# A change to a kernel

A Trainium2 kernel in raw Bass for eight cores. Each change is traced through the code before it is run; then its result is given, and at the end why.

## The inputs

From the reference program:

~~~python
D_MODEL = 1024
BATCH = 8
SEQ = 2048
DEPTH = 4
DEC_BATCH = 128
DEC_SEQ = 4
PAST_LEN = 16384
PAGE_SIZE = 128
EPS = 1e-6
N_A = (DEPTH + 1) // 2
N_B = DEPTH // 2
CHUNK = 128
D_V = 2 * D_MODEL
H_A = 8
HD_A = D_V // H_A
POOL_WINDOWS = (2, 4, 8, 16)
N_POOL_GROUPS = len(POOL_WINDOWS)
GD_B = D_MODEL // N_POOL_GROUPS
POOL_BUF = max(POOL_WINDOWS) - 1
D_FF = 2816
CONV_W = 3
kernel_name = "hybrid_gmlp_pool_convffn_step"
def setup_inputs(seed: int = 0) -> dict:
    key = jax.random.key(seed)
    ks = jax.random.split(key, 20)
    f32 = jnp.float32
    nrm = lambda k, shape, s: jax.random.normal(k, shape, f32) * s
    return {
        "x_prompt": nrm(ks[0], (BATCH, SEQ, D_MODEL), 1.0),
        "x_sample": nrm(ks[1], (DEC_BATCH, DEC_SEQ, D_MODEL), 1.0),
        "state_pool": nrm(ks[2], (N_B, DEC_BATCH, POOL_BUF, D_MODEL), 1.0),
        "state_ffn_conv": nrm(ks[3], (DEPTH, DEC_BATCH, CONV_W - 1, D_FF), 0.5),
        "norm_mix": 1.0 + nrm(ks[4], (DEPTH, D_MODEL), 0.05),
        "norm_ffn": 1.0 + nrm(ks[5], (DEPTH, D_MODEL), 0.05),
        "norm_final": 1.0 + nrm(ks[6], (D_MODEL,), 0.05),
        "w_in_a": nrm(ks[7], (N_A, D_MODEL, 2 * D_V), D_MODEL ** -0.5),
        "g_v_a": 1.0 + nrm(ks[8], (N_A, D_V), 0.05),
        "w_s_a": nrm(ks[9], (N_A, H_A, CHUNK, CHUNK), CHUNK ** -0.5),
        "b_s_a": 1.0 + nrm(ks[10], (N_A, H_A, CHUNK), 0.05),
        "w_out_a": nrm(ks[11], (N_A, D_V, D_MODEL), D_V ** -0.5),
        "w_pool_b": nrm(ks[12], (N_B, N_POOL_GROUPS, GD_B, GD_B), GD_B ** -0.5),
        "scale_b": 1.0 + nrm(ks[13], (N_B, D_MODEL), 0.1),
        "w_gate": nrm(ks[14], (DEPTH, D_MODEL, D_FF), D_MODEL ** -0.5),
        "w_val": nrm(ks[15], (DEPTH, D_MODEL, D_FF), D_MODEL ** -0.5),
        "conv_w": nrm(ks[16], (DEPTH, CONV_W, D_FF), CONV_W ** -0.5),
        "conv_b": nrm(ks[17], (DEPTH, D_FF), 0.01),
        "w_down": nrm(ks[18], (DEPTH, D_FF, D_MODEL), D_FF ** -0.5),
    }
~~~

## The kernel

This version passes the check below. Parts that the changes do not touch are left out, as marked.

~~~python
import numpy as np
from contextlib import ExitStack
import concourse.bass as bass
import concourse.mybir as mybir
from concourse.bass_utils import run_bass_kernel_spmd
F32 = mybir.dt.float32
BF16 = mybir.dt.bfloat16
I32 = mybir.dt.int32
AF = mybir.ActivationFunctionType
ALU = mybir.AluOpType
N_CORES = 8
D = 1024
# ... lines 13 to 15 left out
SEQ = 2048
NSEQ = 16
NG = 2
NP = 1024
NS = 32
NT = NP + NS
TB = [0, 384, 768, 1056]
TW = [384, 384, 288]
KC = 8
FC = 22
# ... lines 26 to 35 left out
def cols(tt):
    return slice(TB[tt], TB[tt + 1])
# ... lines 38 to 45 left out
class Plan:
# ... lines 47 to 49 left out
        self.num = {}
        self.ready = {}
# ... lines 52 to 65 left out
    def up(self, sig, key=None, by=1):
        self.value[sig] = self.value.get(sig, 0) + by
        self.num[sig, key] = self.value[sig]
        return sig, self.value[sig]
    def job(self, name, cost=0.0, **f):
        j = Job(name, f)
        self.jobs.append(j)
        self.clock += cost
        return j
    def at(self, t, fn):
        self.later.append((t, self.nlater, fn))
        self.nlater += 1
        self.later.sort(key=lambda x: (x[0], x[1]))
    def after(self, d, fn):
        self.at(self.clock + d, fn)
# ... lines 81 to 107 left out
        self.stream.append(dict(key=key, name=name, idx=idx, c0=c0, cw=cw, nk=nk, nb=nk * cw * 2))
# ... lines 109 to 120 left out
            u["sem"] = f"d_ring{self.pos % NRS}"
# ... lines 122 to 139 left out
def make_plan():
    p = Plan()
    up, after, at = p.up, p.after, p.at
    stg_free = [None, None, None]
    for g in range(NG):
        for l in range(DEPTH):
            j = l // 2
            if l % 2 == 0:
                for u in range(4):
                    p.unit(("U", g, l, u), "w_in_a", j, u * 512, 512, KC)
                for u in range(4):
                    p.unit(("V", g, l, u), "w_in_a", j, DV + u * 512, 512, KC)
                for q in range(4):
                    p.unit(("O", g, l, q), "w_out_a", j, q * 256, 256, EC)
            else:
                p.unit(("P", g, l), "w_pool_b", j, 0, 256, KC)
            for u in range(6):
                cw = min(512, DFF - u * 512)
                p.unit(("G", g, l, u), "w_gate", l, u * 512, cw, KC)
                p.unit(("A", g, l, u), "w_val", l, u * 512, cw, KC)
            for dc in range(KC):
                p.unit(("D", g, l, dc), "w_down", l, dc * 128, 128, FC)
    def load_x(g, c):
        buf, k = ("xq", c - 3) if g == 0 and 3 <= c < 6 else ("xs", c % 3)
        p.job("load_x", g=g, c=c, buf=buf, k=k)
        up(f"d_{buf}{k}", (g, c), 16)
    def x_in(g, c, alone=False):
        j = p.job("x_in", 1.15, g=g, c=c, alone=alone)
        up("xt", (g, c))
        p.give(j, p.oldest_pair())
        if alone:
            up("xsq", (g, c))
            return j
        up("xTb", (g, c))
# ... lines 174 to 179 stand in the diff
        p.given_back(j.banks, p.ready["xT", j["g"], j["c"]])
    def y_turn(g, c, sid):
        k = c % 3
        free = stg_free[k] if g + 1 < NG else None
        j = p.job("y_turn", 1.0, g=g, c=c, sid=sid, free=free, k0=0)
        up("yt", (g, c))
        p.give(j, p.oldest_pair())
        y_leave(g, c, j)
# ... lines 188 to 196 left out
    def y_last(sid, stats):
# ... lines 198 to 204 left out
        for j in lo:
            p.held.difference_update(j.banks)
            hi = p.job("y_turn", 0.1, g=NG - 1, c=j["c"], sid=sid, free=None, k0=KC - 1)
            hi.banks = j.banks
            up("yt", (NG - 1, j["c"]))
            y_leave(NG - 1, j["c"], hi)
        y_turn(NG - 1, 8, sid)
    def tok_stats(sid, tt, toks, groups, own):
        j = p.job("tok_stats", 0.15 * len(toks), sid=sid, tt=tt, toks=toks, groups=groups, own=own)
        up("tok", (sid, tt))
# ... lines 215 to 217 left out
            up("yrs", (sid, tt))
            return
        p.given_back(j.banks, up("tokin", (sid, tt)))
        up("nws", (sid, tt))
    def norm_steps(sid, to, tt, gidx, dcs, done, of_x=False):
# ... lines 223 to 229 stand in the diff
            up("ssq", (sid, tt))
            box.append(b)
        def s2():
            p.job("rstd", sid=sid, tt=tt, bank=box[0])
            p.held.remove(box[0])
            p.given_back(box, up("ln", (sid, tt)))
            up("rstd", (sid, tt))
        def s3(i):
            p.job("hn", sid=sid, to=to, tt=tt, gidx=gidx, k0=2 * i, of_x=sid[1] if of_x else None)
            up("hn", (to, 2 * i, tt))
            p.ready[to, tt] = up("hn", (to, 2 * i + 1, tt))
# ... lines 241 to 243 left out
    def x_norm(g, to, tt):
        return ("x", g), to, tt, 0, range(KC)
    def x_done(to, tt):
        return lambda: p.tags.add(("h", to, tt))
    def std_norm(sid, to, tt, gidx, d0, dcs, done, of_x=False):
        s1, s2, s3 = norm_steps(sid, to, tt, gidx, dcs, done, of_x)
        after(d0, s1)
        after(d0 + 1.5, s2)
        for i in range(3):
            after(d0 + 3.8 + 1.6 * i, lambda i=i: s3(i))
        after(d0 + 8.6, lambda: s3(3))
    def residual(sid, dc, tt, sq, pl=None):
        up("res", (sid, dc, tt))
        if sq and 2 <= dc < 7:
            up("fold", (sid, dc - 1, tt))
        if sq:
            up("sq", (sid, dc, tt))
        if sq == "last":
            up("yg", (sid, dc, tt))
        if sq == "pool":
            up("xg", (sid, dc, tt))
    def pool_tile(g, l, sid, tt, done):
# ... lines 266 to 269 left out
        def stats():
            toks = [(i, c * 128, span(c)[1]) for i, c in enumerate(chunks)]
            if tt == 2:
                toks.append((3, NP - 15, 47))
            tok_stats(sid, tt, toks, [(128, 0, 3)] if tt < 2 else [(128, 0, 2), (NS, 2, 3), (47, 3, 4)], False)
            if tt == 2:
                p.job("h47", sid=sid, l=l)
                up("h47", sid)
# ... lines 278 to 282 left out
        def hist():
# ... lines 284 to 286 left out
            if tt == 1:
                jb = p.job("hist", 0.4, sid=sid)
                up("hist", sid)
                p.give(jb, [p.oldest()])
                p.given_back(jb.banks, up("pmB", sid))
            if tt == 2:
                after(6.0, rows)
        def rows():
            jb = p.job("rows", 1.7, g=g, j=j, sid=sid, free=stg_free[1])
            up("rows", sid)
# ... lines 297 to 299 left out
        def o(q):
            for ec in (2 * q, 2 * q + 1):
                jb = p.job("po", 0.3, g=g, j=j, l=l, sid=sid, psid=psid, ec=ec, tt=tt)
                up("po", (sid, ec, tt))
                p.give(jb, [p.oldest()])
                p.given_back(jb.banks, up("res", (psid, ec, tt)))
                up("sq", (psid, ec, tt))
            if q == 3 and tt == 2:
                p.release(("P", g, l), ("po", p.num["po", (sid, 7, 2)]))
# ... lines 309 to 311 left out
            if q == 3:
                std_norm(psid, sid + 1, tt, 4 + l, 2.0, range(KC), done)
        after(2.5, stats)
        for i, (c, h) in enumerate([(c, h) for h in range(2) for c in chunks]):
            after(8.0 + 1.0 * i, lambda c=c, h=h: z(c, h))
        after(13.1, hist)
        for q in range(4):
            after(16.0 + 1.8 * q, lambda q=q: o(q))
    def tile_done(g, l, sid, tt, nxt):
        done = lambda: p.tags.add(("h", sid + 1, tt))
        if nxt == "final":
            cs = range(3 * tt, 3 * tt + 3)
            stats = lambda: tok_stats(sid, tt, [(i, c * 128, span(c)[1]) for i, c in enumerate(cs)], [(128, 0, 3)] if tt < 2 else [(128, 0, 2), (NS, 2, 3)], True)
            if g + 1 == NG and tt == 2:
                after(0.0, lambda: y_last(sid, stats))
# ... lines 327 to 339 stand in the diff
                for i in range(4):
                    after(21.5 + 1.4 * i, lambda i=i: s3(i))
            else:
                for c in cs:
                    after(1.3 + 2.0 * (c % 3), lambda c=c: y_turn(g, c, sid))
# ... lines 345 to 351 left out
    def conv_load(g, l):
        p.job("conv_load", g=g, l=l, n=ncv[0])
# ... lines 354 to 361 left out
    def conv_out(g, l, sid):
        free = [(f"d_cout{ci}", p.value.get(f"d_cout{ci}", 0)) for ci in range(3)]
        j = p.job("conv_out", 0.7, g=g, l=l, sid=sid, free=free)
# ... lines 365 to 375 left out
    def pvd_turn():
        j = p.job("pvd_turn", 0.0)
# ... lines 378 to 412 left out
    def gmlp(g, l, sid):
# ... lines 414 to 490 left out
        def stat_samp():
            jb = p.job("stat_samp", 0.3, sid=sid)
            up("samp", sid)
# ... lines 494 to 503 left out
        after(2.4, stat_samp)
        after(5.0, lambda: s_part(7))
        after(14.0, s_last)
        after(9.5, v_out)
        after(3.0, lambda: conv_load(g, l))
        after(20.0, conv_turn)
        for half in range(2):
            for tt in range(3):
                for dc in range(4 * half, 4 * half + 4):
# ... lines 513 to 515 left out
                    jb = p.job("o", TW[tt] / 150.0, u=u, sid=sid, dc=dc, tt=tt)
# ... lines 517 to 519 left out
                    p.given_back(jb.banks, ("res", p.num["res", (sid, dc, tt)]))
# ... lines 521 to 525 left out
    def ffn(g, l, sid, nxt):
        if l % 2:
            steps = [(fc, tt) for us in ((0, 1), (2,), (3,), (4,), (5,)) for tt in range(3) for u in us for fc in range(4 * u, min(4 * u + 4, FC))]
        else:
            steps = [(fc, tt) for tts in ((0, 1), (2,)) for u in (0, 1) for tt in tts for fc in range(4 * u, 4 * u + 4)]
            steps += [(fc, tt) for u in range(2, 6) for tt in range(3) for fc in range(4 * u, min(4 * u + 4, FC))]
        vbank = {}
        if nxt == "final":
            def ahead():
# ... lines 535 to 542 stand in the diff
            p.require(("h", sid, tt))
            ug, ua = p.ensure(("G", g, l, fc // 4)), p.ensure(("A", g, l, fc // 4))
            gb = p.oldest()
            p.held.add(gb)
            ab = p.oldest()
            p.held.add(ab)
            vbank[i] = ab
            jb = p.job("gate", (TW[tt] + (2 if tt else 0)) / 300.0, u=ug, g=g, l=l, sid=sid, i=i, fc=fc, tt=tt)
# ... lines 551 to 553 left out
            jv = p.job("val", TW[tt] / 300.0, u=ua, sid=sid, i=i, fc=fc, tt=tt)
            s = up("val", (sid, i))
            p.give(jv, [ab])
            if tt == 2 and (fc % 4 == 3 or fc == FC - 1):
# ... lines 558 to 563 left out
        def prod(i):
# ... lines 565 to 568 left out
            p.num["mTt", (sid, tt)] = p.num["mT", (sid, i)]
# ... lines 570 to 578 left out
        after(4.0, lambda: conv_out(g, l, sid))
        if g == NG - 1:
            after(12.0, lambda: prompt_out(l, sid))
        if nxt == "pool":
            after(6.0, lambda: conv_load(g, l + 1))
            after(30.0, conv_turn)
        if nxt == "final":
            p.job("warm", sid=sid)
            up("warm", sid)
        sq = {"final": "fin" if g + 1 < NG else "last", "std": "std", "pool": "pool"}[nxt]
# ... lines 589 to 591 left out
        for dc, tt in order:
# ... lines 593 to 664 left out
    sid = 0
# ... lines 666 to 674 left out
def build_program():
# ... lines 676 to 680 left out
    x_prompt = din("x_prompt", [SEQ, D])
    x_sample = din("x_sample", [NSEQ * 4, D])
# ... lines 683 to 711 left out
    num, ready = plan.num, plan.ready
    def at(sig, key=None):
        return sig, num[sig, key]
    es = ExitStack()
    with es:
# ... lines 717 to 721 left out
        def alloc(name, shape, dt, off=None):
            nb = int(np.prod(shape[1:])) * (4 if dt in (F32, I32) else 2)
            if off is None:
                off = cursor[0]
                cursor[0] = al(off + nb)
            assert off + nb <= base + ARENA_BYTES, (name, off + nb - base, ARENA_BYTES)
            return nc.alloc_sbuf_tensor_at(name, list(shape), dt, offset=off), off, al(off + nb)
        xT, _, _ = alloc("xT", [128, KC, NT], F32)
        ring, _, _ = alloc("ring", [128, RING // 2], BF16)
        ident, _, _ = alloc("ident", [128, 128], F32)
        maskT, _, _ = alloc("maskT", [128, 128], F32)
        onesb, _, _ = alloc("onesb", [128, 128], BF16)
        epsb, _, _ = alloc("epsb", [128, 1], F32)
        pvd, _, _ = alloc("pvd", [128, KC, 12], F32)
        pvf, _, _ = alloc("pvf", [128, FC, 16], F32)
        msmf, _, _ = alloc("msmf", [128, 8, 32], F32)
        msmp, _, _ = alloc("msmp", [128, 8, 32], BF16)
        brow, _, _ = alloc("brow", [128, 2, 8, 32], BF16)
        browM, _, _ = alloc("browM", [128, 2, 512], BF16)
        band, _, _ = alloc("band", [128, 4, BANDW], BF16)
        zl, _, _ = alloc("zl", [128, 2, D], BF16)
        convhist, _, _ = alloc("convhist", [128, DEPTH, FC, 2], F32)
        rstd, _, _ = alloc("rstd", [128, NT], F32)
        stg, _, _ = alloc("stg", [128, 2, D], F32)
        vstat, _, _ = alloc("vstat", [128, 4, 4], F32)
        nwt, _, _ = alloc("nwt", [128, 2], F32)
        ASb, o_ASb, _ = alloc("ASb", [128, FC, 8, 6], F32)
        ysx, _, _ = alloc("ysx", [128, D], F32, o_ASb)
        cin, _, _ = alloc("cin", [128, 3, 128], F32)
        cout, _, _ = alloc("cout", [128, 3, 128], F32)
        junk, _, _ = alloc("junk", [128, 1024], BF16)
        nws, _, _ = alloc("nws", [128, 3, 4], F32)
        hB, _, e_hB = alloc("hB", [128, KC, NT], BF16, cursor[0])
        UB, _, e_UB = alloc("UB", [128, EC, NT], BF16, e_hB)
        gvb, _, e_gvb = alloc("gvb", [128, DV], F32, e_UB)
        wsf, _, e_wsf = alloc("wsf", [128, 8, 128], F32, e_gvb)
        wsp, _, e_wsp = alloc("wsp", [128, 2, 8 * 128], BF16, e_wsf)
        vsb, _, e_vsb = alloc("vsb", [128, DV], F32, e_wsp)
        vb, _, e_vb = alloc("vb", [128, 2, DV], BF16, e_vsb)
        sel, _, e_sel = alloc("sel", [128, 4, 32], F32, e_vb)
        gvs, _, _ = alloc("gvs", [128, 512], F32, e_sel)
        mT, _, e_mT = alloc("mT", [128, FC, NT], BF16, e_hB)
        cb, _, e_cb = alloc("cb", [128, 4, 384], F32, e_mT)
        cst, _, _ = alloc("cst", [128, FC * 16], F32, e_mT)
        sqb, _, e_sqb = alloc("sqb", [128, 2, KC, 384], BF16, e_cb)
        h47, _, e_h47 = alloc("h47", [128, KC, 47], F32, e_sqb)
# ... lines 768 to 773 stand in the diff
        def sq_of(tt, kc, own):
            if own:
                return hB[:, kc, cols(tt)]
            if tt == 2 and kc < 2:
                return sqx[:, kc, :]
# ... lines 779 to 784 stand in the diff
                return xs[0:n, c % 3, :]
            return ysx[0:n, :] if c % 3 == 2 else stg[0:n, c % 3, :]
        psum = es.enter_context(nc.psum_tensor("psum", [128, 4096], F32))
        def bank(b, c0=0, c1=512):
            return psum[:, b * 512 + c0: b * 512 + c1]
        def pair(b, n=1024):
            return psum[:, b * 512:b * 512 + n]
        sem = {s: es.enter_context(nc.semaphore("s_" + s)) for s in plan.value}
# ... lines 793 to 798 left out
            def wait_ge(self, sig, value):
                if self.seen.get(sig, 0) < value:
                    self.h.wait_ge(sem[sig], value)
                    self.seen[sig] = value
# ... lines 803 to 807 left out
        def tensor_program():
# ... lines 809 to 813 left out
            def x_in(j):
                g, c = j["g"], j["c"]
                n = span(c)[1]
                name, k = xs_slot(g, c)
                pe.wait_ge(*at(f"d_{name}{k}", (g, c)))
                pe.wait_ge(*at("d_ident"))
                bank_free(j)
                pv = pair(j.banks[0]).rearrange("p (k c) -> p k c", c=128)
                for kc in range(KC):
                    i = tr(pv[:, kc, 0:n], xbuf[name][0:n, k, kc * 128:(kc + 1) * 128], ident[0:n, 0:n])
                i.then_inc(sem["xt"], 1)
            def y_turn(j):
                g, c = j["g"], j["c"]
                col0, n = span(c)
                if g + 1 < NG:
                    pe.wait_ge(*at("res", (j["sid"], 7, c // 3)))
                else:
                    pe.wait_ge(*at("yg", (j["sid"], 7, c // 3)))
                bank_free(j)
                pv = pair(j.banks[0])
                for kc in range(j["k0"], KC):
                    i = tr(pv[0:n, kc * 128:(kc + 1) * 128], xT[:, kc, col0:col0 + n], ident[:])
                i.then_inc(sem["yt"], 1)
            def y_lo(j):
                c = j["c"]
                col0, n = span(c)
                pe.wait_ge(*at("yg", (j["sid"], KC - 2, c // 3)))
# ... lines 841 to 844 left out
            def tok_stats(j):
# ... lines 846 to 848 left out
                pe.wait_ge(*at("sq", (sid, 7, tt)))
# ... lines 850 to 854 left out
                ins.then_inc(sem["tok"], 1)
            def ssq(j):
# ... lines 857 to 860 left out
                pe.wait_ge(*j["src"])
# ... lines 862 to 865 left out
            def pvd_turn(j):
# ... lines 867 to 888 left out
            def conv_out(j):
# ... lines 890 to 894 left out
            def prompt_out(j):
                pe.wait_ge("mT", num["mTt", (j["sid"], 2)])
# ... lines 897 to 907 left out
            def u(j):
                tt, ec = j["tt"], j["ec"]
                w = wview(j["u"])
                pe.wait_ge(*ready[j["sid"], tt])
# ... lines 912 to 917 left out
            def v(j):
                c, h = j["c"], j["h"]
                col0, n = span(c)
                pe.wait_ge(*ready[j["sid"], c // 3])
# ... lines 922 to 929 left out
            def v_samp(j):
                pe.wait_ge(*ready[j["sid"], 2])
# ... lines 932 to 937 left out
            def stat_samp(j):
# ... lines 939 to 943 left out
                i.then_inc(sem["samp"], 1)
# ... lines 945 to 979 left out
            def gate(j):
# ... lines 981 to 984 left out
                pe.wait_ge(*ready[j["sid"], tt])
# ... lines 986 to 999 left out
            def d_lo(j):
                dc, tt = j["dc"], j["tt"]
                w = wview(j["u"])
                pe.wait_ge("mT", num["mTt", (j["sid"], tt)])
# ... lines 1004 to 1007 left out
            def d(j):
                dc, tt = j["dc"], j["tt"]
                w = wview(j["u"])
                pe.wait_ge("mT", num["mTt", (j["sid"], tt)])
# ... lines 1012 to 1020 left out
            def z(j):
# ... lines 1022 to 1028 left out
                for q in range(2):
                    for cc in range(2):
                        kc = 4 * h + 2 * q + cc
                        i = mm(bank(j.banks[0], q * 256, (q + 1) * 256)[0:n, :], lhsT=hB[:, kc, col0:col0 + n], rhs=w[:, kc, :], start=(cc == 0), stop=(cc == 1))
                i.then_inc(sem["z"], 1)
            def hist(j):
# ... lines 1035 to 1040 left out
                i.then_inc(sem["hist"], 1)
            def rows(j):
                pe.wait_ge(*at("h47", j["sid"]))
                bank_free(j)
                b = j.banks[0]
                for kc in range(KC):
                    i = tr(psum[0:47, b * 512 + kc * 128:b * 512 + (kc + 1) * 128], h47[:, kc, :], ident[:])
                i.then_inc(sem["rows"], 1)
            def po(j):
                g, jj, ec, tt, sid = j["g"], j["j"], j["ec"], j["tt"], j["sid"]
                wpv = wview(plan.units["P", g, j["l"]])
                gi, c0 = ec // 2, 3 * tt
                mms = []
                if tt > 0:
                    mms.append((0, 16, z_rows(c0 - 1, ec), band[:, gi, 128:144]))
                elif g > 0:
                    pe.wait_ge(*at("zl", jj))
                    mms.append((0, 16, zl[:, jj, ec * 128:(ec + 1) * 128], band[:, gi, 128:144]))
                for c in range(c0, min(c0 + 3, 8)):
                    wd = 144 if (c < c0 + 2 and c < 7) else 128
                    b0 = 144 if (g == 0 and c == 0) else 0
                    mms.append(((c - c0) * 128, wd, z_rows(c, ec), band[:, gi, b0:b0 + wd]))
                    if b0:
                        mms.append((0, 16, z_rows(c, ec), band[:, gi, 288:304]))
                if tt == 2:
                    pe.wait_ge(*at("pmB", sid))
                    mms.append((256, NS, z_rows(8, ec), band[0:NS, gi, 336:336 + NS]))
                    for cc in range(2):
                        mms.append((256, NS, wpv[:, 2 * gi + cc, (ec % 2) * 128:(ec % 2 + 1) * 128], pmB[:, 2 * gi + cc, :]))
                pe.wait_ge(*at("d_band"))
                pe.wait_ge(*at("zc", (sid, c0 + 2, ec // 4)))
# ... lines 1072 to 1074 left out
                i.then_inc(sem["po"], 1)
            work = dict(x_in=x_in, y_turn=y_turn, y_lo=y_lo, tok_stats=tok_stats, ssq=ssq, pvd_turn=pvd_turn, pvf_turn=pvf_turn, conv_turn=conv_turn,
                        conv_out=conv_out, prompt_out=prompt_out, ws_turn=ws_turn, u=u, v=v, v_samp=v_samp, stat_samp=stat_samp, s=s, o=o, gate=gate, val=val,
                        d_lo=d_lo, d=d, z=z, hist=hist, rows=rows, po=po)
            for j in plan.jobs:
                if j.name in work:
                    work[j.name](j)
        def scalar_program():
# ... lines 1083 to 1087 left out
            def ident_load(j):
                nc.scalar.dma_start(out=ident[:], in_=c_ident).then_inc(sem["d_ident"], 16)
            def x_in(j):
                g, c = j["g"], j["c"]
                col0, n = span(c)
                a.wait_ge(*at("xt", (g, c)))
                pv = pair(j.banks[0]).rearrange("p (k c) -> p k c", c=128)
                if j["alone"]:
                    act(out=hB[:, :, col0:col0 + n], in_=pv[:, :, 0:n], func=AF.Square).then_inc(sem["xsq"], 1)
                    return
# ... lines 1098 to 1103 stand in the diff
                pv = pair(j.banks[0]).rearrange("p (k c) -> p k c", c=128)
                act(out=xT[:, :, col0:col0 + n], in_=pv[:, :, 0:n], func=AF.Copy).then_inc(sem["xTa"], 1)
            def warm(j):
                a.wait_ge(*at("ones", 1))
                act(out=nwt[:, 0:1], in_=epsb[:, 0:1], func=AF.Ln).then_inc(sem["warm"], 1)
            def tok_stats(j):
# ... lines 1110 to 1115 left out
                a.wait_ge(*at("tok", (sid, tt)))
# ... lines 1117 to 1123 left out
            def y_turn(j):
                g, c = j["g"], j["c"]
                n = span(c)[1]
                if g + 1 < NG:
                    return
                if c >= 3:
                    a.wait_ge(*at(f"d_y{c % 3}", (g, c - 3)))
                a.wait_ge(*at("yt", (g, c)))
                a.wait_ge(*at("yrs", (j["sid"], c // 3)))
                act(out=y_slot(g, c)[:, 512:D], in_=bank(j.banks[1])[0:n, :], func=AF.Copy, scale=nws[0:n, 2, c % 3:c % 3 + 1]).then_inc(sem["youtb"], 1)
            def rstd_(j):
# ... lines 1135 to 1137 left out
                act(out=rstd[:, cols(tt)], in_=bank(j["bank"], 0, TW[tt]), func=AF.Ln, bias=epsb[:, 0:1], scale=1.0 / D).then_inc(sem["ln"], 1)
                a.wait_ge(*at("ln", (sid, tt)))
                act(out=rstd[:, cols(tt)], in_=rstd[:, cols(tt)], func=AF.Exp, scale=-0.5).then_inc(sem["rstd"], 1)
            def square(sid, dc, tt, out):
                a.wait_ge(*at("res", (sid, dc, tt)))
                act(out=out, in_=xT[:, dc, cols(tt)], func=AF.Square).then_inc(sem["sq"], 1)
            def o(j):
                square(j["sid"], j["dc"], j["tt"], hB[:, j["dc"], cols(j["tt"])])
            def d(j):
                sid, dc, tt, sq = j["sid"], j["dc"], j["tt"], j["sq"]
                if sq in ("std", "fin", "last"):
                    square(sid, dc, tt, hB[:, dc, cols(tt)])
                    if sq == "last":
                        act(out=xT[:, dc, cols(tt)], in_=xT[:, dc, cols(tt)], func=AF.Copy, scale=pvd[:, dc, 8:9]).then_inc(sem["yg"], 1)
                elif sq == "pool":
                    if tt == 2 and dc >= 2:
                        a.wait_ge(*at("tok", (sid, 0)))
                    square(sid, dc, tt, sq_of(tt, dc, False))
                    a.wait_ge(*at("pvd"))
                    act(out=hB[:, dc, cols(tt)], in_=xT[:, dc, cols(tt)], func=AF.Copy, scale=pvd[:, dc, j["l"] + 1:j["l"] + 2]).then_inc(sem["xg"], 1)
            def po(j):
                square(j["psid"], j["ec"], j["tt"], hB[:, j["ec"], cols(j["tt"])])
            def z(j):
                sid, tt, c, h = j["sid"], j["tt"], j["c"], j["h"]
                col0, n = span(c)
                if c == 8:
                    out = mT[0:NS, 18 + 2 * h:20 + 2 * h, 768:1024]
                    inn = bank(j.banks[0])[0:NS, :].rearrange("p (a b) -> p a b", b=256)
# ... lines 1166 to 1171 left out
            def hist(j):
                a.wait_ge(*at("hist", j["sid"]))
                act(out=pmB[:, :, :], in_=bank(j.banks[0], 0, KC * NS).rearrange("p (k c) -> p k c", c=NS), func=AF.Copy).then_inc(sem["pmB"], 1)
            def rows(j):
# ... lines 1176 to 1178 left out
                a.wait_ge(*at("rows", sid))
# ... lines 1180 to 1183 left out
            def conv_turn(j):
# ... lines 1185 to 1187 left out
                act(out=ASb[:, :, :, 0:2], in_=bank(j.banks[0], 0, FC * 16).rearrange("p (f s r) -> p f s r", s=8, r=2), func=AF.Copy).then_inc(sem["as0"], 1)
            def conv_out(j):
# ... lines 1190 to 1194 left out
            def prompt_out(j):
                a.wait_ge(*j["free"])
                a.wait_ge(*at("pro", j["sid"]))
                act(out=cout[0:2 * FC, 0, :], in_=bank(j.banks[0], 0, 128)[0:2 * FC, :], func=AF.Copy).then_inc(sem["proc"], 1)
            def bias_rows(j):
# ... lines 1200 to 1203 left out
                        act(out=browM[32 * n:32 * n + 1, jj, :].rearrange("o (h r i) -> o h r i", r=2, i=128),
                            in_=stg[32 * n:32 * n + 1, 0, jj * 256:(jj + 1) * 256].rearrange("o (h i) -> o h i", i=128).unsqueeze(2).broadcast_to([1, 2, 2, 128]), func=AF.Copy)
                    for n in range(4):
                        i = act(out=brow[32 * n:32 * n + 1, jj, :, :].rearrange("o h (s i) -> o h s i", i=4),
                                in_=stg[32 * n:32 * n + 1, 0, 512 + 32 * jj:544 + 32 * jj].rearrange("o (h i) -> o h i", i=4).unsqueeze(2).broadcast_to([1, 8, 8, 4]), func=AF.Copy)
# ... lines 1209 to 1214 stand in the diff
                sid, c, h = j["sid"], j["c"], j["h"]
                n = span(c)[1]
                hs = slice(h * 1024, (h + 1) * 1024)
                if c > 0:
                    a.wait_ge(*at("vb", (sid, c - 1, h)))
# ... lines 1220 to 1224 left out
                act(out=junk[0:n, :], in_=vsb[0:n, hs], func=AF.Square, scale=DV ** -0.5, accum_out=vstat[0:n, c % 2, h:h + 1]).then_inc(sem["vsq"], 1)
# ... lines 1226 to 1232 left out
            def v_samp(j):
# ... lines 1234 to 1240 left out
                act(out=junk[:, 0:512], in_=vsb[:, 0:512], func=AF.Square, scale=DV ** -0.5, accum_out=vstat[:, 0, 0:1]).then_inc(sem["vsq"], 1)
            def conv(j):
                sid, i, fc, tt, l, g, b = j["sid"], j["i"], j["fc"], j["tt"], j["l"], j["g"], j["bank"]
                nt, cu = TW[tt], i % 4
                npr = nt if tt < 2 else NP - TB[2]
                if ("fold", (sid - 1, 5, 2)) in num:
# ... lines 1247 to 1258 left out
            def prod(j):
                sid, i, tt = j["sid"], j["i"], j["tt"]
                nt, cu = TW[tt], i % 4
                a.wait_ge(*at("conv", (sid, i)))
                act(out=cb[:, cu, 0:nt], in_=cb[:, cu, 0:nt], func=AF.Silu).then_inc(sem["silu"], 1)
            def cst_(j):
                sid = j["sid"]
                a.wait_ge(*at("cb", (sid, 65)))
# ... lines 1267 to 1273 stand in the diff
                if j.name == "z":
                    last_z[0] = num["zc", (j["sid"], j["c"], j["h"])]
                if j.name in work:
                    work[j.name](j)
        def vector_program():
# ... lines 1279 to 1311 left out
            def x_in(j):
                if j["alone"]:
                    return
                g, c = j["g"], j["c"]
                col0, n = span(c)
                v.wait_ge(*at("xt", (g, c)))
                pv = pair(j.banks[0]).rearrange("p (k c) -> p k c", c=128)
# ... lines 1319 to 1324 stand in the diff
                v.wait_ge(*at("yt", (g, c)))
                v.wait_ge(*at("yrs", (j["sid"], c // 3)))
                if j["free"]:
                    v.wait_ge(*j["free"])
                if g + 1 < NG and c % 3 == 2:
                    v.wait_ge(*at("cst", j["sid"]))
                if g + 1 == NG:
                    if c >= 3:
                        v.wait_ge(*at(f"d_y{c % 3}", (g, c - 3)))
                    ts_(out=y_slot(g, c)[:, 0:512], in0=bank(j.banks[0])[0:n, :], scalar1=nws[0:n, 2, c % 3:c % 3 + 1], scalar2=None, op0=ALU.mult).then_inc(sem["yout"], 1)
                    return
                v.wait_ge(*at("d_gfin", g))
                stt(out=y_slot(g, c), in0=pair(j.banks[0])[0:n, :], scalar=nws[0:n, 2, c % 3:c % 3 + 1], in1=gfin[0:n, :], op0=ALU.mult, op1=ALU.mult).then_inc(sem["yout"], 1)
            def tok_stats(j):
# ... lines 1339 to 1344 left out
                v.wait_ge(*at("tok", (sid, tt)))
# ... lines 1346 to 1350 left out
            def hn(j):
                tt, to = j["tt"], j["to"]
                v.wait_ge(*at("pvd"))
                if j["of_x"] is not None:
                    for c in range(3 * tt, 3 * tt + 3):
                        v.wait_ge(*ready["xT", j["of_x"], c])
                v.wait_ge(*at("rstd", (j["sid"], tt)))
                for kc in (j["k0"], j["k0"] + 1):
                    stt(out=hB[:, kc, cols(tt)], in0=xT[:, kc, cols(tt)], scalar=pvd[:, kc, j["gidx"]:j["gidx"] + 1], in1=rstd[:, cols(tt)],
                        op0=ALU.mult, op1=ALU.mult).then_inc(sem["hn"], 1)
            def add(sid, dc, tt, b):
                tt_(out=xT[:, dc, cols(tt)], in0=bank(b, 0, TW[tt]), in1=xT[:, dc, cols(tt)], op=ALU.add).then_inc(sem["res"], 1)
            def fold(sid, dc, tt, where):
                acc = fold_acc(tt)
                mine = sq_of(tt, dc, where)
                v.wait_ge(*at("sq", (sid, dc, tt)))
# ... lines 1367 to 1378 left out
            def d(j):
                sid, dc, tt, sq = j["sid"], j["dc"], j["tt"], j["sq"]
# ... lines 1381 to 1384 left out
            def h47_(j):
                T0 = NP - 15
                v.wait_ge(*at("res", (j["sid"], 7, 2)))
                tt_(out=h47[:, :, :], in0=xT[:, :, T0:NT], in1=pvd[:, :, j["l"]:j["l"] + 1].broadcast_to([128, KC, 47]), op=ALU.mult).then_inc(sem["h47"], 1)
            def po(j):
                ec, tt, jj = j["ec"], j["tt"], j["j"]
                v.wait_ge(*at("po", (j["sid"], ec, tt)))
                stt(out=xT[:, ec, cols(tt)], in0=bank(j.banks[0], 0, TW[tt]), scalar=pvd[:, ec, 9 + jj:10 + jj], in1=xT[:, ec, cols(tt)],
                    op0=ALU.mult, op1=ALU.add).then_inc(sem["res"], 1)
            def pvd_turn(j):
# ... lines 1395 to 1440 left out
            def stat_samp(j):
                sid = j["sid"]
                v.wait_ge(*at("samp", sid))
# ... lines 1444 to 1454 left out
            def s(j):
# ... lines 1456 to 1461 left out
                else:
                    s_in = psum[:, DV:2 * DV].rearrange("p (u x) -> p u x", x=512)[:, :, 0:4 * NS].rearrange("p u (q t) -> p u q t", t=NS)
                    uv = UB[:, :, col0:col0 + n].rearrange("p (u q) t -> p u q t", q=4)
                tt_(out=uv, in0=s_in, in1=uv, op=ALU.mult).then_inc(sem["su"], 1)
            def conv(j):
                sid, i, fc, tt, l, b = j["sid"], j["i"], j["fc"], j["tt"], j["l"], j["bank"]
                nt, cu = TW[tt], i % 4
                npr = nt if tt < 2 else NP - TB[2]
# ... lines 1470 to 1481 left out
                stt(out=cv, in0=ASb[:, fc, :, 0:4], scalar=w[0], in1=cv, op0=ALU.mult, op1=ALU.add)
                cp(out=convhist[:, l, fc, :], in_=bank(b, npr, npr + 2)).then_inc(sem["conv"], 1)
            def prod(j):
                sid, i, fc, tt = j["sid"], j["i"], j["fc"], j["tt"]
                nt, cu = TW[tt], i % 4
# ... lines 1487 to 1493 stand in the diff
                if j.name in work:
                    work[j.name](j)
        def gpsimd_program():
            q = Engine(nc.gpsimd)
            dma = nc.gpsimd.dma_start
# ... lines 1499 to 1501 left out
            def wload(j):
# ... lines 1503 to 1505 left out
                elif u["key"] == ("U", 0, 0, 1):
                    q.wait_ge(*at("rstd", (("x", 0), 0)))
# ... lines 1508 to 1511 left out
                src = weights[u["name"]][u["idx"]].rearrange("(k p) f -> p k f", p=128)[:, :, u["c0"]:u["c0"] + u["cw"]]
                dma(out=wview(u), in_=src).then_inc(sem[u["sem"]], 16)
            def hist_load(j):
                sq0 = j["g"] * 8
                q.wait_ge(*at("d", (j["sid"], 7, 0)))
                dma(out=mT[0:120, 18:22, 0:256], in_=state_pool[j["j"], sq0 * 15:(sq0 + 8) * 15, :].rearrange("r (a b) -> r a b", b=256)).then_inc(sem["d_hist"], 16)
# ... lines 1518 to 1520 left out
            def band_load(j):
                dma(out=band[:], in_=c_band.rearrange("p (a b) -> p a b", b=BANDW)).then_inc(sem["d_band"], 16)
            work = dict(start=start, wload=wload, hist_load=hist_load, setup_pool=setup_pool, band_load=band_load)
            for j in plan.jobs:
                if j.name in work:
                    work[j.name](j)
        def sync_program():
            sp = Engine(nc.sync)
            dma = nc.sync.dma_start
            def x_rows(g, c):
                return x_prompt[g * NP + c * 128:g * NP + (c + 1) * 128, :] if c < 8 else x_sample[g * NS:(g + 1) * NS, :]
            def load_x(j):
                g, c, k = j["g"], j["c"], j["k"]
                if g == 0 and c >= 6:
                    sp.wait_ge(*plan.units["U", 0, 0, 0]["landed"])
                    sp.wait_ge(*at("xt", (0, c - 6)))
                elif g > 0 and c < 3:
                    sp.wait_ge(*at("tok", (4, 2)))
# ... lines 1539 to 1544 stand in the diff
            def y_turn(j):
                g, c = j["g"], j["c"]
                n = span(c)[1]
                dst = y_prompt[g * NP + c * 128:g * NP + c * 128 + 128, :] if c < 8 else y_sample[g * NS:(g + 1) * NS, :]
                sp.wait_ge(*at("yout", (g, c)))
                if g + 1 < NG:
                    dma(out=dst, in_=y_slot(g, c)).then_inc(sem[f"d_ys{c % 3}"], 16)
                else:
                    sp.wait_ge(*at("youtb", (g, c)))
                    dma(out=dst, in_=y_slot(g, c)).then_inc(sem[f"d_y{c % 3}"], 16)
            def rows(j):
                jj, sq0 = j["j"], j["g"] * 8
                sp.wait_ge(*at("rowc", j["sid"]))
                dma(out=pool_sample[jj].rearrange("(s r) d -> s r d", r=15)[sq0:sq0 + 8, 11:15, :], in_=stg[15:47, 1, :]).then_inc(sem["d_rows"], 16)
                if j["g"] == NG - 1:
                    dma(out=pool_prompt[jj, :, :], in_=stg[0:15, 1, :]).then_inc(sem["d_rows"], 16)
            def conv_load(j):
                r0, n = j["g"] * 16, j["n"]
                if n > 0:
                    sp.wait_ge(*at("cvt", n - 1))
                else:
                    sp.wait_ge(*at("pvf_t"))
                for ci, f0, nf in BLOCKS:
                    dma(out=cin[0:nf * 16, ci, :], in_=state_ffn[j["l"], r0:r0 + 16, f0 * 128:(f0 + nf) * 128].rearrange("r (f c) -> f r c", c=128)).then_inc(sem[f"d_cin{ci}"], 16)
            def conv_out(j):
                r0 = j["g"] * 16
                sp.wait_ge(*at("cout", j["sid"]))
                for ci, f0, nf in BLOCKS:
                    dma(out=conv_sample[j["l"], r0:r0 + 16, f0 * 128:(f0 + nf) * 128].rearrange("r (f c) -> f r c", c=128), in_=cout[0:nf * 16, ci, :]).then_inc(sem[f"d_cout{ci}"], 16)
            def prompt_out(j):
                sp.wait_ge(*at("proc", j["sid"]))
                dma(out=conv_prompt[j["l"], :, :].rearrange("r (f c) -> f r c", c=128), in_=cout[0:2 * FC, 0, :]).then_inc(sem["d_cout0"], 16)
            def pvf_load(j):
                for ci, f0, nf in BLOCKS:
                    dma(out=cin[0:12 * nf, ci, :], in_=conv_w[:, f0 * 128:(f0 + nf) * 128].rearrange("r (f c) -> r f c", c=128)).then_inc(sem[f"d_cin{ci}"], 16)
                    dma(out=cin[12 * nf:16 * nf, ci, :], in_=conv_b[:, f0 * 128:(f0 + nf) * 128].rearrange("r (f c) -> r f c", c=128)).then_inc(sem[f"d_cvb{ci}"], 16)
            def carry(j):
                sp.wait_ge(*at("v", (0, 2, 1)))
                for jj in range(2):
                    dma(out=pool_sample[jj].rearrange("(s r) d -> s r d", r=15)[:, 0:11, :],
                        in_=state_pool[jj].rearrange("(s r) d -> s r d", r=15)[:, 4:15, :]).then_inc(sem["d_carry"], 16)
            def bias_load(j):
                for n in range(4):
                    dma(out=stg[32 * n:32 * n + 1, 0, 0:512].rearrange("o (j x) -> o j x", x=256), in_=b_s_a[:, n * 256:(n + 1) * 256].unsqueeze(0)).then_inc(sem[f"d_bias{n}"], 16)
                for n in range(4):
                    dma(out=stg[32 * n:32 * n + 1, 0, 512:576].rearrange("o (j h i) -> o j h i", h=8, i=4),
                        in_=b_s_a.rearrange("j (h i) -> j h i", i=128)[:, :, 0:4].unsqueeze(0)).then_inc(sem[f"d_bias{4 + n}"], 16)
            def mask_load(j):
                dma(out=maskT[:], in_=c_maskT).then_inc(sem["d_mask"], 16)
            def gvb_load(j):
                sid = j["sid"]
                if sid == 6 or sid == 0:
                    sp.wait_ge(*at("xt", (0, 5)))
                if sid > 0:
                    sp.wait_ge(*at("d", (sid - 1, 7, 2)))
                dma(out=gvb[:], in_=g_v_a[j["j"]].partition_broadcast(128)).then_inc(sem["d_gvb"], 16)
            def gvs_load(j):
                sp.wait_ge(*at("v", (j["sid"], 1, 1)))
                for u in range(4):
                    dma(out=gvs[32 * u:32 * u + 32, :], in_=g_v_a[j["j"], u * 512:(u + 1) * 512].partition_broadcast(32)).then_inc(sem["d_gvs"], 16)
            def ws_load(j):
                sp.wait_ge(*j["free"])
                dma(out=stg[:, 1, :].rearrange("p (h j) -> p h j", j=128), in_=w_s_a[j["j"]].rearrange("h i j -> i h j")).then_inc(sem["d_ws"], 16)
            def msm_load(j):
                sid = j["sid"]
                sp.wait_ge(*at("msm0"))
                if ("msmp", sid - 3) in num:
                    sp.wait_ge(*at("msmp", sid - 3))
                sp.wait_ge(*at("wsf", (sid, 1)))
                for s in range(8):
                    dma(out=msmf[4 * s:4 * s + 4, :, 4 * s:4 * s + 4], in_=wsf[0:4, :, 0:4]).then_inc(sem["d_msm"], 16)
            def v_out(j):
                sr0 = j["g"] * NS
                sp.wait_ge(*at("vout", j["sid"]))
                for u in range(4):
                    dma(out=gmlp_v[j["j"], sr0:sr0 + NS, u * 512:(u + 1) * 512], in_=stg[32 * u:32 * u + 32, 0, 0:512]).then_inc(sem["d_vout"], 16)
            def gfin_load(j):
# ... lines 1622 to 1628 stand in the diff
                if j.name in work:
                    work[j.name](j)
            for s, total in plan.value.items():
                if s.startswith("d_"):
                    sp.wait_ge(s, total)
# ... lines 1634 to 1661 left out
def make_in_maps(inputs, n_cores=N_CORES):
# ... lines 1663 to 1675 left out
    xp = f(inputs["x_prompt"]); xs = f(inputs["x_sample"])
    sp = f(inputs["state_pool"]); sf = f(inputs["state_ffn_conv"])
# ... lines 1678 to 1701 left out
~~~

## The check

Each version is built for the chip and then run in the instruction-level simulator with its race detector on. The run must end, and the outputs must be finite and agree with the reference within bounds. A version can fail by a data race, a semaphore race, a deadlock, NaN or inf, wrong values, a read of memory that it has not written, or a refusal by the build. The simulator fills memory that was never written with NaN and refuses most reads of bytes that still belong to an earlier tile.

## Change 1, to the kernel above

~~~diff
--- before.py
+++ after.py
@@ -174,6 +174,18 @@
         up("xsqa", (g, c))
         p.ready["xT", g, c] = up("xT", (g, c))
         p.given_back(j.banks, p.ready["xT", g, c], up("xsq", (g, c)))
+    def load_xb(tt):
+        p.job("load_xb", tt=tt)
+        up(f"d_xb{tt}", None, (768, 768, 576)[tt])
+    def x_blk(to, tt):
+        p.job("x_blk", tt=tt)
+        for kc in range(KC):
+            s = up("xblk", (tt, kc))
+        for c in range(3 * tt, 3 * tt + 3):
+            p.ready["xT", 1, c] = s
+        for kc in range(KC):
+            up("xbsq", (tt, kc))
+        p.num["xsq", (1, 3 * tt + 2)] = p.num["xbsq", (tt, KC - 1)]
     def x_copy(j):
         p.job("x_copy", g=j["g"], c=j["c"]).banks = j.banks
         p.ready["xT", j["g"], j["c"]] = up("xTa", (j["g"], j["c"]))
@@ -223,7 +235,7 @@
         box = []
         def s1():
             j = p.job("ssq", 0.16 * len(dcs), sid=sid, tt=tt, dcs=dcs,
-                      src=("xsq", p.num["xsq", (sid[1], 3 * tt + 2)]) if of_x else ("sq", p.num["sq", (sid, 7, tt)]))
+                      src=("xsq" if sid[1] == 0 else "xbsq", p.num["xsq", (sid[1], 3 * tt + 2)]) if of_x else ("sq", p.num["sq", (sid, 7, tt)]))
             b = p.oldest()
             p.held.add(b)
             p.give(j, [b])
@@ -327,13 +339,15 @@
                 return
             after(2.4 if g + 1 < NG else 1.2, stats)
             if g + 1 < NG:
-                def change(c):
-                    y_turn(g, c, sid)
-                    x_in(g + 1, c)
-                    if c < 6:
-                        load_x(g + 1, c + 3)
+                if tt == 0:
+                    load_xb(1)
+                def swap():
+                    x_blk(sid + 1, tt)
+                    if tt == 0:
+                        load_xb(2)
                 for c in cs:
-                    after((3.4 if tt < 2 else 5.0) + 4.6 * (c % 3), lambda c=c: change(c))
+                    after((3.4 if tt < 2 else 5.0) + 2.8 * (c % 3), lambda c=c: y_turn(g, c, sid))
+                after(11.0, swap)
                 s1, s2, s3 = norm_steps(*x_norm(g + 1, sid + 1, tt), x_done(sid + 1, tt), True)
                 after(18.0, s1)
                 after(19.5, s2)
@@ -535,8 +549,7 @@
                 if g + 1 < NG:
                     p.job("gfin_load", g=g, sid=sid)
                     up("d_gfin", g, 16)
-                    for c in range(3):
-                        load_x(g + 1, c)
+                    load_xb(0)
             after(30.0, ahead)
         def gate(i):
             fc, tt = steps[i]
@@ -768,6 +781,8 @@
         pmB, _, e_pmB = alloc("pmB", [128, KC, NS], BF16, e_h47)
         sqx, _, _ = alloc("sqx", [128, 2, 288], BF16, e_pmB)
         xs, _, e_xs = alloc("xs", [128, 3, D], F32, e_cb)
+        xl, _, _ = alloc("xl", [128, KC, 384], F32, e_cb)
+        mTf, _, _ = alloc("mTf", [128, FC, NT // 2], F32, e_hB)
         xq, _, _ = alloc("xq", [128, 3, D], F32, e_UB)
         gfin, _, _ = alloc("gfin", [128, D], F32, e_xs)
         xbuf = {"xs": xs, "xq": xq}
@@ -779,6 +794,10 @@
             return sqb[:, tt % 2, kc, 0:TW[tt]]
         def fold_acc(tt):
             return cb[:, 1 + tt, 0:TW[tt]]
+        def x_land(tt, kc):
+            if tt == 1:
+                return mTf[:, 6 + 2 * kc:8 + 2 * kc, 0:192]
+            return xl[:, kc, 0:TW[tt]]
         def y_slot(g, c):
             n = span(c)[1]
             if g + 1 == NG:
@@ -1098,6 +1117,11 @@
                 act(out=hB[:, 0:4, col0:col0 + n], in_=pv[:, 0:4, 0:n], func=AF.Square).then_inc(sem["xsqa"], 1)
                 a.wait_ge(*at("xTb", (g, c)))
                 act(out=hB[:, 4:8, col0:col0 + n], in_=pv[:, 4:8, 0:n], func=AF.Square).then_inc(sem["xsq"], 1)
+            def x_blk(j):
+                tt = j["tt"]
+                for kc in range(KC):
+                    a.wait_ge(*at("xblk", (tt, kc)))
+                    act(out=hB[:, kc, cols(tt)], in_=xT[:, kc, cols(tt)], func=AF.Square).then_inc(sem["xbsq"], 1)
             def x_copy(j):
                 g, c = j["g"], j["c"]
                 col0, n = span(c)
@@ -1209,6 +1233,8 @@
                 i.then_inc(sem["brow"], 1)
             def u(j):
                 tt, ec = j["tt"], j["ec"]
+                if j["sid"] == 6 and tt == 0 and ec >= 6:
+                    a.wait_ge(*at("xblk", (1, KC - 1)))
                 a.wait_ge(*at("u", (j["sid"], ec, tt)))
                 act(out=UB[:, ec, cols(tt)], in_=bank(j.banks[0], 0, TW[tt]), func=AF.Gelu_apprx_tanh).then_inc(sem["gelu"], 1)
             def v(j):
@@ -1267,7 +1293,7 @@
                 a.wait_ge(*at("mT", (sid, 64)))
                 act(out=cst[:, :].rearrange("p (f s r) -> p f s r", s=8, r=2), in_=ASb[:, :, :, 4:6], func=AF.Copy).then_inc(sem["cst"], 1)
             last_z = [0]
-            work = dict(warm=warm, ident_load=ident_load, x_in=x_in, x_copy=x_copy, tok_stats=tok_stats, y_turn=y_turn, rstd=rstd_, o=o, d=d, po=po, z=z, hist=hist, rows=rows,
+            work = dict(warm=warm, ident_load=ident_load, x_in=x_in, x_blk=x_blk, x_copy=x_copy, tok_stats=tok_stats, y_turn=y_turn, rstd=rstd_, o=o, d=d, po=po, z=z, hist=hist, rows=rows,
                         zl=zl_copy, conv_turn=conv_turn, conv_out=conv_out, prompt_out=prompt_out, bias_rows=bias_rows, u=u, v=v, wsp=wsp_, v_samp=v_samp,
                         conv=conv, prod=prod, cst=cst_)
             for j in plan.jobs:
@@ -1319,6 +1345,15 @@
                 cp(out=xT[:, 4:8, col0:col0 + n], in_=pv[:, 4:8, 0:n]).then_inc(sem["xTb"], 1)
                 v.wait_ge(*at("xsqa", (g, c)))
                 cp(out=xT[:, 0:4, col0:col0 + n], in_=pv[:, 0:4, 0:n]).then_inc(sem["xT"], 1)
+            def x_blk(j):
+                tt = j["tt"]
+                v.wait_ge(*at(f"d_xb{tt}"))
+                v.wait_ge(*at("yt", (0, 3 * tt + 2)))
+                for kc in range(KC):
+                    out = xT[:, kc, cols(tt)]
+                    if tt == 1:
+                        out = out.rearrange("p (h x) -> p h x", x=192)
+                    nc.vector.transpose(out=out, in_=x_land(tt, kc)).then_inc(sem["xblk"], 1)
             def y_turn(j):
                 g, c = j["g"], j["c"]
                 n = span(c)[1]
@@ -1487,7 +1522,7 @@
                 v.wait_ge(*at("val", (sid, i)))
                 v.wait_ge(*at("silu", (sid, i)))
                 tt_(out=mT[:, fc, cols(tt)], in0=cb[:, cu, 0:nt], in1=bank(j["bank"], 0, nt), op=ALU.mult).then_inc(sem["mT"], 1)
-            work = dict(x_in=x_in, y_turn=y_turn, tok_stats=tok_stats, hn=hn, o=o, d=d, h47=h47_, po=po, pvd_turn=pvd_turn,
+            work = dict(x_in=x_in, x_blk=x_blk, y_turn=y_turn, tok_stats=tok_stats, hn=hn, o=o, d=d, h47=h47_, po=po, pvd_turn=pvd_turn,
                         pvf_turn=pvf_turn, ws_turn=ws_turn, sel=sel_, spread=spread, vb=vb_, vstat=vstat_, vb_samp=vb_samp, stat_samp=stat_samp, v_out=v_out,
                         s=s, conv=conv, prod=prod)
             for j in plan.jobs:
@@ -1539,6 +1574,20 @@
                 elif g > 0:
                     sp.wait_ge(*at("xt", (g, c - 3)))
                 dma(out=xbuf[j["buf"]][0:span(c)[1], k, :], in_=x_rows(g, c)).then_inc(sem[f"d_{j['buf']}{k}"], 16)
+            def load_xb(j):
+                tt = j["tt"]
+                sp.wait_ge(*(at("tok", (4, 2)), at("d", (5, 7, 0)), at("xblk", (0, KC - 1)))[tt])
+                t0, n = NP + TB[tt], min(384, NP - TB[tt])
+                src = x_prompt[t0:t0 + n, :].rearrange("(t i) (k q j) -> t q i k j", i=32, q=4, j=32)
+                samp = x_sample[NS:2 * NS, :].rearrange("i (k q j) -> q i k j", q=4, j=32)
+                for t in range(TW[tt] // 32):
+                    for q in range(4):
+                        qs = slice(32 * q, 32 * q + 32)
+                        if tt == 1:
+                            out = mTf[qs, 6 + t // 6:22:2, (t % 6) * 32:(t % 6 + 1) * 32]
+                        else:
+                            out = xl[qs, :, t * 32:(t + 1) * 32]
+                        dma(out=out, in_=src[t, q] if t * 32 < n else samp[q]).then_inc(sem[f"d_xb{tt}"], 16)
             def vec_load(j):
                 for i, (src, a, b) in enumerate(((norm_mix, 0, 4), (norm_ffn, 4, 8), (norm_final, 8, 9), (scale_b, 9, 11))):
                     dma(out=stg[a:b, 1, :], in_=src).then_inc(sem[f"d_vec{i}"], 16)
@@ -1622,7 +1671,7 @@
                 sp.wait_ge(*at("rows", j["sid"] - 1))
                 sp.wait_ge(*at("po", (j["sid"] - 1, 7, 2)))
                 dma(out=gfin[:], in_=norm_final[0].partition_broadcast(128)).then_inc(sem["d_gfin"], 16)
-            work = dict(load_x=load_x, vec_load=vec_load, y_turn=y_turn, rows=rows, conv_load=conv_load, conv_out=conv_out,
+            work = dict(load_x=load_x, load_xb=load_xb, vec_load=vec_load, y_turn=y_turn, rows=rows, conv_load=conv_load, conv_out=conv_out,
                         prompt_out=prompt_out, pvf_load=pvf_load, carry=carry, bias_load=bias_load, mask_load=mask_load, gvb_load=gvb_load, gvs_load=gvs_load, ws_load=ws_load,
                         msm_load=msm_load, v_out=v_out, gfin_load=gfin_load)
             for j in plan.jobs:
~~~

### Trace

1. The diff, hunk by hunk.
   - Plan: adds `load_xb(tt)` (semaphores `d_xb0..2`, by 768, 768, 576) and `x_blk` (`xblk`, `xbsq`, 8 each per tile). It sets `ready["xT",1,c]` and `num["xsq",(1,3tt+2)]`.
   - `norm_steps`: the `src` of `ssq` becomes `xbsq` for group 1.
   - `tile_done`: `change` is replaced by three `y_turn`s plus `swap` at 11.0; `load_xb(1)` goes at tile 0's end and `load_xb(2)` after tile 0's swap.
   - `ahead`: `load_xb(0)` replaces three `load_x`.
   - Allocation: `xl` at `e_cb` and `mTf` at `e_hB`, both aliases; `x_land` selects one.
   - Scalar: `x_blk` squares into `hB`; `u` gains a wait for sid 6, tile 0, `ec >= 6`.
   - Vector: `x_blk` transposes from the landing into `xT`.
   - Sync: `load_xb` DMAs. Three work tables are extended.

2. Counts. `TW[tt] // 32` gives 12, 12, 9; times 4 quadrants gives 48, 48, 36 DMAs; times 16 gives 768, 768, 576. These equal the declared totals. DMAs share a semaphore, and the Trainium skill's DMA page warns that an intermediate value identifies no bytes. The only compute wait is for the whole total, with no later load on the same semaphore, so this closes.

3. Shapes and layout. `src[t, q]` is [32 i, 8 k, 32 j], with j contiguous (128 bytes). `xl[qs, :, t*32:(t+1)*32]` is [32, 8, 32].
   - It places x[32t+i, 128k+32q+j] at partition 32q+i, column 32t+j. A transpose within each 32x32 block gives partition 32q+j, column 32t+i, which is what `xT` needs.
   - The VectorE page states that its transpose works in independent 32x32 blocks, SBUF to SBUF, so no cross-quadrant move is wanted.
   - Tile 2: n = min(384, 256) = 256. t = 0..7 reads the prompt; t = 8 takes `samp[q]`, rows 32..63, into columns 256..287. All 288 columns are written.

4. Tile 1 landing. `6 + t // 6:22:2` gives rows 6, 8, ..., 20 for t = 0..5 and 7, 9, ..., 21 for t = 6..11, eight each.
   - For t = 0, k = 0 the row is 6; for t = 7, k = 3 it is 13, columns 32..63; for t = 11, k = 7 it is 21, columns 160..191.
   - `x_land(1, kc)` reads rows 6+2kc and 7+2kc, columns 0..191. The `xT` output viewed as (2, 192) puts t = 6 at column 192. Names and bytes match.
   - Each run of 192 holds six whole blocks, so no block straddles the two rows. Operands are fp32 in SBUF with one input. The skill states no rank limit for this transpose, so a builder check on the three-dimensional form remains an unknown.

5. Can `load_xb(0)` hit a live `sqb`? `xl` is 8*384*4 = 12288 bytes, exactly the span of `sqb` and of `xs`. The load waits `at("tok", (4, 2))`. That PE work comes after the last pool squares, and `tok_stats` waits `("sq", (sid, 7, tt))`. `gfin` starts at `e_xs`, beyond. Closed. `load_xb(2)` reuses `xl` after `xblk (0, 7)`, the last transpose of tile 0. Closed.

6. Can `load_xb(1)` hit a live `mT`? A row of `mTf` is 2112 bytes, as in `mT`; 192 fp32 is 768 bytes, which is `cols(0)` in bf16. Readers of those columns are the tile 0 `d` matmuls of sid 5, and the load waits `at("d", (5, 7, 0))`. Tiles 1 and 2 of `mT` occupy other bytes of each row. Closed if dc 7 is tile 0's last matmul; the `order` line is left out.

7. `xT` overwrite. DVE waits `("yt", (0, 3 * tt + 2))`. The y_turns are planned at 3.4, 6.2, 9.0 (or 5.0, 7.8, 10.6), before 11.0, and all three chunks' PE reads precede that increment, since matmuls complete in program order. ScalarE's square reads of the old `xT` precede `tok_stats`, which PE runs at 2.4, before those turns. Closed.

8. `hB` overwrite by the new squares. Its last readers are the folds (DVE, earlier) and `tok_stats` on PE, before `yt`; ScalarE waits `xblk`, which follows `yt`. `ssq` waits `xbsq` 8, 16 or 24 for the tile; `p.num["xsq", ...]` is set at 11.0 and read at 18.0. `hn` waits `rstd`, so PE has finished with the squares. Its `ready["xT", 1, c]` is the `xblk` of kc 7. Closed.

9. Who next writes the landing bytes of tile 1? They run from 12672 to 45120 past `e_hB`.
   - `UB` spans 0..33792 with the same row stride: rows 6..15, tile 0 columns. The new `u` wait on `xblk (1, KC - 1)` guards them.
   - `gvb` spans 33792..41984, so landing rows 16..19 lie inside it. `gvb_load` for sid 6 waits `xt (0, 5)` and `("d", (5, 7, 2))`, and neither names `xblk`. This is the sharpest suspicion.

10. Is `x_blk(1)` ordered before `d (5, 7, 2)`? `ssq` of tile 1 is planned 18.0 after tile 1 ends, on PE, and it waits `xbsq`, hence the tile 1 transposes.
    - The cost of `o` is TW/150, that is 16 accumulations at 2400 columns per µs. On that scale a tile 2 `d` (22 accumulations, 288 columns) costs 2.64. Seven of them are 18.5, and `tok_stats` 0.45 and three turns at 1.0 add 3.45, so about 21.9 elapse before `d(7, 2)`.
    - With tile-major order, the `ssq` precedes that matmul in the PE queue. Then `d` transitively orders `gvb_load` after the reads. The `order` and `d` cost lines are left out, so this is an inference rather than a printed guarantee.

11. `wsf` spans 41984..46080 and holds landing rows 20 and 21. The wait `at("wsf", ...)` in `msm_load` signals its producer, whose printed candidate is `ws_turn` in the vector table; its body is left out. If that is DVE work of the next gmlp, it is likely queued behind `hn` of tile 1, which waits for the `xblk` of kc 7. `wsp` begins at 46080, past 45120.

12. Tile 2 in `xl` (52608..64896) overlaps `vsb` (50176..58368) and `vb`. ScalarE writes `vsb` after `v`, and the stream puts U units before V units. If the left-out loop runs `u` for tile 2 first, PE waits `ready[6, 2]`, made by `hn` after `x_blk(2)`. `sel` and `gvs` lie past 66560. No conflict appears.

13. Deadlock. Sync issues `load_xb(0)` in `ahead`, `load_xb(1)` once tile 0's matmuls end, then tile 0's y stores, then `load_xb(2)` behind `xblk (0, 7)`. DVE's `x_blk(0)` needs only `d_xb0` and `yt`. `x_blk(1)` needs `d_xb1`, already issued. `x_blk(2)` needs `d_xb2`, issued before tile 1's turns finish. No cycle. No printed wait names `xt (1, c)` except in the now unused branch of `load_x`. The final loop waits for all `d_` totals.

14. Weighing. Layout, counts, landing slices and reuse of `xl`, `xT` and `hB` all close. The riskiest access is `gvb_load` over rows 16..19 of the tile 1 landing; it is held by `pe.wait_ge(*j["src"])` in `ssq`, ahead of `d (5, 7, 2)`, on the planned timing. If that timing fails, a data race comes first; second is a refusal of the three-dimensional transpose. The forecast is a pass.

Verdict before the run: it passes the check (chance of passing: 71 in 100).

### Result

The version failed with a data race.

~~~text
RaceCondition: Single-core race (core 0)
WRITE(gvb_70) without proper synchronization with prior op READ(mTf_86) which is DVE instruction #1837, but this WRITE is only synchronized with DVE instructions through #1831. The current op is SDMA packets on HWDGE queue of SP (qSPDynamicHW) engines 0,1,2,3,4,5,6,7,8,9,10,11,12,13,14,15 (#231 on engine 0).
Prior Instruction I-30619 : DVE StreamTranspose out=[dt.float32@xT_43_set+5664:[[8448, 128], [1, 384]]] in=[dt.float32@mTf_86_set+8448:[[11616, 128], [528, 2], [1, 192]]]  update:S[s_xblk]++1
Current Instruction I-34890 :  SP DMACopy out=[dt.float32@gvb_70_set:[[2048, 128], [1, 2048]]] in=[dt.float32@g_v_a_set:[[0, 128], [1, 2048]]] queue=qSPDynamicHW mode=Copy oob_is_err=True cce_op=AluOpType.bypass single_packet=False ant_dge_precooked=True  update:S[s_d_gvb]+=16
~~~

## Trying a fix

Step 9 already named this access. The READ at `mTf` offset 8448 is row 16 (8448 / 528), and its output offset 5664 is 5 * 1056 + 384, so #1837 is kc 5 of `x_blk(1)`. The WRITE is known ordered only through #1831, so step 10's inferred `ssq` ordering did not hold. `gvb_load` must itself wait for `xblk`.

~~~diff
--- before.py
+++ after.py
@@ -1647,4 +1647,6 @@
                 if sid > 0:
                     sp.wait_ge(*at("d", (sid - 1, 7, 2)))
+                if sid == 6:
+                    sp.wait_ge(*at("xblk", (1, KC - 1)))
                 dma(out=gvb[:], in_=g_v_a[j["j"]].partition_broadcast(128)).then_inc(sem["d_gvb"], 16)
             def gvs_load(j):
~~~

The wait covers all eight tile 1 transposes, and through their wait on `d_xb1` the landing writes too. No count or space changes. The new risk is a deadlock on SP: `x_blk(1)` needs `load_xb(1)` and the y stores of tile 0, which are likely queued before `gvb_load`, and it does not need `load_xb(2)`. A hidden fault in `wsf` or `vsb`, whose producers are partly left out, weighs more. A pass is likely. Chance of passing: 81 in 100.

The patched version passed the check.

The pass confirms that the `xblk` wait removes the reported race and brings no deadlock; the patched version was not run on a chip. It cures the fault, and gives up any overlap of the `gvb` load of sid 6 with the transposes of `x_blk(1)`. That `x_blk(1)` needs tile 0's y stores, and where they are queued, were guesses at left-out lines. The pass covers `wsf` as well, since the race detector reported nothing there, but it does not show which wait orders the `wsf` writes, because their producer is left out.

## Why change 1 failed

The rule is that a write over a landing must be ordered after every reader of it, on whichever engine; it comes from the message and the code. Before the change, `mT`'s last readers here were the `d` matmuls of sid 5, so the wait on `d` protected `gvb_load`. A chip could be harmed: the Trainium skill's architecture page calls unsynchronized access to the same memory a real hazard, so `g_v_a` could replace prompt data before it is transposed (not run).

The trace in hindsight. Step 9 had found the pair, with "neither names `xblk`". Step 10 put "the `ssq` precedes that matmul in the PE queue" on a cost for `d` extrapolated from `o` and an assumed tile-major order. The sum 18.48 + 0.45 + 3.0 = 21.93 is right arithmetic on unverified terms, and the message refutes the order it claims.

The printed `u` hunk was a hint against it, though not proof, since a wait can also be added only for safety. If `ssq` of tile 1 came before `d (5, 7, 2)` on PE, the later `u` matmuls of sid 6 would already carry the order, and the added ScalarE wait on `xblk (1, KC - 1)` would be redundant. That wait guards the `UB` writes; `gvb_load`, another writer of the same landing, received none.

Step 14 then called the access "held" on planned timing. The three-dimensional transpose that it ranked second was built, and stands unchanged in the patched version. Step 11's `wsf` suspicion gets no new wait there, and that version passes the check.

To carry over. When a DMA landing is aliased onto a buffer and gains a reader on another engine, check every later writer of those bytes for a wait that reaches that reader. A PE count covers a DVE read only if PE is shown to have waited for it, directly or through another engine, and planned times on an extrapolated cost and an assumed order do not show that.
